# A change to a kernel

A Trainium2 kernel in Tile. Each change is traced through the code before it is run; then its result is given, and at the end why.

## The inputs

From the reference program:

~~~python
D_MODEL = 1024
BATCH = 1
SEQ = 1024
DEPTH = 1
DEC_BATCH = 8
DEC_SEQ = 8
PAST_LEN = 1024
PAGE_SIZE = 128
HEAD_DIM = 64
N_HEADS = D_MODEL // HEAD_DIM
N_KV_HEADS = 4
GQA_GROUP = N_HEADS // N_KV_HEADS
ATTN_W = N_HEADS * HEAD_DIM
KV_W = N_KV_HEADS * HEAD_DIM
WINDOW = 128
BLOCK = 128
CHUNK = 128
GMLP_CH = 128
GMLP_GROUPS = 6
GMLP_W = GMLP_GROUPS * GMLP_CH
D_FF = 2816
CONV_W = 3
EPS = 1e-5
NEG = -1e30
IN_SIZES = (ATTN_W, KV_W, KV_W, GMLP_W, GMLP_W, D_MODEL, D_MODEL)
IN_COLS = ATTN_W + 2 * KV_W + 2 * GMLP_W + 2 * D_MODEL
kernel_name = 'hybrid_swa_sink_gmlp_convffn_step'
_drawn_inputs = setup_inputs
def setup_inputs(seed: int = 0) -> dict:
    key = jax.random.key(seed)
    ks = jax.random.split(key, 24)
    f32 = jnp.float32
    def nrm(k, shape, scale):
        return jax.random.normal(k, shape, f32) * scale
    win_buf = min(WINDOW, PAST_LEN)
    return {
        'x_prompt': nrm(ks[0], (BATCH, SEQ, D_MODEL), 1.0),
        'x_sample': nrm(ks[1], (DEC_BATCH, DEC_SEQ, D_MODEL), 1.0),
        'cache_win_k': nrm(ks[2], (DEPTH, DEC_BATCH, win_buf, N_KV_HEADS, HEAD_DIM), 1.0),
        'cache_win_v': nrm(ks[3], (DEPTH, DEC_BATCH, win_buf, N_KV_HEADS, HEAD_DIM), 1.0),
        'state_conv': nrm(ks[4], (DEPTH, DEC_BATCH, CONV_W - 1, 2 * D_FF), 1.0),
        'norm_mix': 1.0 + nrm(ks[5], (DEPTH, D_MODEL), 0.02),
        'w_in': nrm(ks[6], (DEPTH, D_MODEL, IN_COLS), D_MODEL ** -0.5),
        'sinks': nrm(ks[7], (DEPTH, N_HEADS), 1.0),
        'gmlp_ln_g': 1.0 + nrm(ks[8], (DEPTH, GMLP_W), 0.02),
        'gmlp_ln_b': nrm(ks[9], (DEPTH, GMLP_W), 0.02),
        'gmlp_ws': nrm(ks[10], (DEPTH, GMLP_GROUPS, CHUNK, CHUNK), CHUNK ** -0.5),
        'gmlp_bs': 1.0 + nrm(ks[11], (DEPTH, GMLP_GROUPS, CHUNK), 0.05),
        'w_branch_attn': nrm(ks[12], (DEPTH, ATTN_W, D_MODEL), ATTN_W ** -0.5),
        'w_branch_gmlp': nrm(ks[13], (DEPTH, GMLP_W, D_MODEL), GMLP_W ** -0.5),
        'w_out': nrm(ks[14], (DEPTH, D_MODEL, D_MODEL), D_MODEL ** -0.5),
        'norm_ffn': 1.0 + nrm(ks[15], (DEPTH, D_MODEL), 0.02),
        'w_up': nrm(ks[16], (DEPTH, D_MODEL, 2 * D_FF), D_MODEL ** -0.5),
        'conv_w': nrm(ks[17], (DEPTH, CONV_W, 2 * D_FF), CONV_W ** -0.5),
        'conv_b': nrm(ks[18], (DEPTH, 2 * D_FF), 0.02),
        'w_down': nrm(ks[19], (DEPTH, D_FF, D_MODEL), D_FF ** -0.5),
        'norm_final': 1.0 + nrm(ks[20], (D_MODEL,), 0.02),
    }
def setup_inputs(seed=0):
    import zlib
    import numpy as np
    out = dict(_drawn_inputs(seed))
    spreads = {}
    factors = {'sinks': 24.316,
     'gmlp_ln_g': 24.417,
     'gmlp_ln_b': 24.312,
     'gmlp_bs': 3.139,
     'norm_ffn': 2.866,
     'conv_b': 3.838,
     'norm_final': 25.734}
    for name, (base, spread) in spreads.items():
        noise = np.random.default_rng([zlib.crc32(name.encode()), seed]).standard_normal(out[name].shape)
        drawn = base * np.exp(spread * noise) if base else spread * noise
        out[name] = __import__('jax').numpy.asarray(drawn.astype(out[name].dtype))
    for name, factor in factors.items():
        out[name] = (out[name] * factor).astype(out[name].dtype)
    return out
~~~

## The kernel

This version passes the check below. Parts that the changes do not touch are left out, as marked.

~~~python
from contextlib import ExitStack
import concourse.bass as bass
import concourse.tile as tile
from concourse import mybir
F32 = mybir.dt.float32
F32R = mybir.dt.float32r
I32 = mybir.dt.int32
AF = mybir.ActivationFunctionType
ALU = mybir.AluOpType
AX = mybir.AxisListType
PSUM = bass.MemoryType.PSUM
DRAM = bass.MemoryType.DRAM
P = 128
D = 1024
KD = 8
NS = 64
NPR = 1024
T = NS + NPR
HT = T // 2
NKV = 4
NH = 16
NG = 6
GW = 768
# ... lines 24 to 28 left out
def layer(tc, a):
    nc = tc.nc
    V, S, G, PE = nc.vector, nc.scalar, nc.gpsimd, nc.tensor
    def split(hi, lo, src, pin=False):
        for x in (S.copy(hi, src), V.tensor_sub(lo, src, hi.bitcast(F32))):
            if pin:
                tc.keep_in_program_order(x)
    def scale_split(hi, lo, src, by):
        S.activation(hi, src, AF.Copy, scale=by)
        V.scalar_tensor_tensor(lo, src, by, hi.bitcast(F32), ALU.mult, ALU.subtract)
    with ExitStack() as top:
        dram = top.enter_context(tc.tile_pool(name="dram", bufs=1, space=DRAM))
        x1d = [dram.tile([P, T], F32, name=f"x1d_{c}") for c in range(KD)]
        zd = [[dram.tile([P, 594], F32, name=f"zd_{f}_{e}") for e in range(2)] for f in range(FEW)]
        td = [dram.tile([P, 7, HT], F32, name=f"td_{i}") for i in range(NFF // 2)]
        cst = top.enter_context(tc.tile_pool(name="cst", bufs=1))
# ... lines 45 to 51 left out
        S.copy(warm, eps)
        gains = cst.tile([P, 3, KD], F32, name="c_gains")
        nc.scalar.dma_start(gains, a["gains"])
        ones = cst.tile([P, P], F32, name="c_ones")
        V.memset(ones, 1.0)
        ident = cst.tile([P, P], F32, name="c_ident")
        class Weights:
            def __init__(self, pool, raws, slots):
                self.pool, self.raws = pool, raws
                self.rings, self.n_slot, self.left = [(pool, slots)], 0, None
# ... lines 62 to 68 stand in the diff
            def add_pair(self, a_, b_, spread=False):
                if spread:
                    self.in_place.add(len(self.items))
                self.units += [(len(self.items), j) for j in (SPREAD if spread else range(7))]
                self.items.append(((a_, b_), KD, None))
            def add_own(self, load, src):
                self.units.append((len(self.items), "own"))
                self.items.append(((load,), 4, src))
            def add_pre(self, src, k):
                self.units.append((len(self.items), "pre"))
                self.items.append(((None,), k, src))
            def slot(self, pairs=False):
                rings = self.rings if pairs else self.rings[:1]
                at = self.n_slot % sum(n for _, n in rings) if pairs else 0
# ... lines 83 to 87 left out
            def half(self, pairs):
                if self.left is None or self.left[0] != pairs:
# ... lines 90 to 92 left out
                _, h, l = self.left
# ... lines 94 to 100 left out
                    t = self.pool.tile([P, KD, P], F32, name="wraw", bufs=self.raws)[:, 0:k]
                self.last = nc.sync.dma_start(t, src)
                return t
            def load(self, upto):
                while self.loaded < min(upto, len(self.items)):
                    srcs, k, _ = self.items[self.loaded]
                    ts = []
                    if srcs[0] is None:
                        srcs = ()
                    elif callable(srcs[0]):
                        ts.append(srcs[0]())
                        srcs = ()
                    for src in srcs:
                        t = self.pool.tile([P, KD, P], F32, name="wraw", bufs=self.raws)
                        self.last = nc.sync.dma_start(t[:, 0:k, :], src[:, 0:k, :])
                        ts.append(t)
                    self.raw[self.loaded] = ts
                    self.loaded += 1
            def start(self, places):
                for i, place in enumerate(places):
                    self.raw[i] = [self.pool.tile([P, KD, P], F32, name="wraw", bufs=self.raws)]
                self.loaded = self.emitted = self.used = len(places)
                self.first = places
            def load_part(self, i, lo, hi):
                self.last = nc.sync.dma_start(self.raw[i][0][:, lo:hi], self.items[i][0][0][:, lo:hi])
            def split_part(self, i, lo, hi):
                h, l = self.first[i]
                split(h[:, lo:hi], l[:, lo:hi], self.raw[i][0][:, lo:hi])
                if hi == KD:
                    self.raw.pop(i)
            def total(self, name):
                if name not in self.sums:
                    ta, tb = self.raw[self.units[self.emitted][0]]
# ... lines 134 to 136 left out
                    if name in ("s2", "s4") and self.units[self.emitted][0] in self.in_place:
                        t = x
                    else:
                        t = self.sm.tile([P, 4, P], F32, name="ws", bufs=2)
# ... lines 141 to 143 left out
            def emit(self, upto):
                while self.emitted < min(upto, len(self.units)):
                    i, j = self.units[self.emitted]
                    _, k, dest = self.items[i]
                    if j not in ("own", "pre") and dest and not dest[0]():
                        break
                    self.load(i + 1)
                    t = self.raw[i][0] if j != "pre" else None
                    if j == "pre":
                        h, l = self.slot() if k > 4 else self.half(True)
                        for e, to in enumerate((h, l)):
                            self.last = nc.sync.dma_start(to[:, 0:k].bitcast(F32), dest[:, e])
                    elif j == "own":
                        h, l = self.half(False)
                        split(h, l, dest(t))
# ... lines 159 to 164 stand in the diff
                        split(h[:, 0:k], l[:, 0:k], t[:, 0:k, :])
                    else:
                        h, l = self.half(j != "half")
                        src = t[:, 0:k, :]
                        if j != "half":
                            tb = self.raw[i][1]
                            src = (lambda: t[:, 0:4], lambda: self.total("s1"),
                                   lambda: self.total("s2"), lambda: self.total("s4"),
                                   lambda: self.total("s3"), lambda: t[:, 4:8],
                                   lambda: tb[:, 4:8])[j]()
                        split(h, l, src)
                    self.made[self.emitted] = (h, l)
                    self.emitted += 1
                    if self.emitted == len(self.units) or self.units[self.emitted][0] != i:
                        self.raw.pop(i)
                        self.sums = {}
            def get(self, ahead=1, loads=3):
# ... lines 182 to 189 left out
                return self.made.pop(u)
        def mm3(ps, chunks, w, hs, k0, k1, nk):
            wh, wl = w
            for k in range(k0, k1):
                ah, al = hs[k]
                for i, (u, v) in enumerate(((wh, ah), (wh, al), (wl, ah))):
                    for lo, c0, c1 in chunks:
                        PE.matmul(ps[:, lo:lo + c1 - c0], u[:, k, :], v[:, c0:c1],
                                  start=(k == 0 and i == 0), stop=(k == nk - 1 and i == 2))
        W = Weights(top.enter_context(tc.tile_pool(name="wp", bufs=2)), 4, 4)
        W.sm = top.enter_context(tc.tile_pool(name="sm", bufs=2))
# ... lines 201 to 203 left out
        def right(stack, name, bufs=1):
            return stack.enter_context(tc.tile_pool(name=name, bufs=bufs, side="right", reuse_waits="tile"))
        def combine(t4, b11, b12, b21, b22, eng=G):
            eng.tensor_sub(t4[:, 0], b11, b12)
            eng.tensor_sub(t4[:, 2], b22, b12)
            V.scalar_tensor_tensor(t4[:, 1], t4[:, 2], -1.0, b11, ALU.mult, ALU.subtract)
            V.scalar_tensor_tensor(t4[:, 3], t4[:, 1], -1.0, b21, ALU.mult, ALU.subtract)
        def wt(i):
            return a["wt"][i].rearrange("p (k c) -> p k c", c=P)
        class Chain:
            def __init__(self, g, tx, ps, keeps, places, spread=False):
                self.g, self.n2, self.tx = g, (288, 256)[g], tx[g]
                self.ps, self.keeps, self.places, self.spread = ps, keeps, places, spread
                self.bank, self.kept = {}, {}
            def keep(self, name, src, by=1.0):
# ... lines 219 to 221 left out
                else:
                    S.activation(t, src, AF.Copy, scale=by)
                self.kept[name] = t
            def put(self, e, half, op, x, y):
                for to, lo, hi in self.places(e, half):
                    op(to, pick(x, to, lo, hi), pick(y, to, lo, hi))
            def product(self, j, w):
# ... lines 229 to 231 left out
                first = name not in self.bank
                if first:
                    self.bank[name] = self.ps.tile([P, 512], F32, name="st")[:, :self.n2]
                ps = self.bank[name]
                wh, wl = w
                for kk in range(4):
                    th, tl = (x[:, (0, 1, 2, 6, 3, 5, 4)[j]] for x in self.tx[kk])
                    for i, (u, v) in enumerate(((wh, th), (wh, tl), (wl, th))):
                        PE.matmul(ps, u[:, kk, :], v, start=first and kk + i == 0,
                                  stop=kk == 3 and i == 2, skip_group_check=True)
# ... lines 242 to 246 left out
                elif j == 2:
                    self.keep("u", ps)
                    if self.spread:
                        G.tensor_sub(kept["n"], kept["n"], kept["u"])
                        self.put(1, 1, G.tensor_sub, kept["n"], kept["5"])
                elif j == 3:
                    self.put(0, 1, V.tensor_add, kept["u"], ps)
                elif j == 4:
                    self.keep("n", ps, -1.0)
                    if not self.spread:
                        self.put(1, 1, G.tensor_sub, kept["n"], kept["5"])
                elif j == 5:
                    self.put(0, 0, V.tensor_add, kept["1"], ps)
                elif self.spread:
                    for to, lo, hi in self.places(1, 0):
                        V.scalar_tensor_tensor(to, pick(ps, to, lo, hi), -1.0, pick(kept["u"], to, lo, hi),
                                               ALU.mult, ALU.subtract)
                else:
                    for to, lo, hi in self.places(1, 0):
                        S.activation(to, pick(ps, to, lo, hi), AF.Copy, scale=-1.0)
# ... lines 267 to 269 left out
        groups = [dict(g=0, n=576, off=0, soff=NS, base=192, mbase=448, blk0=0,
                       chunks=[(192, 0, 320), (512, 320, 576)],
                       toks=[("s", 0), *((i, NS + P * i) for i in range(4))]),
                  dict(g=1, n=512, off=576, soff=0, base=0, mbase=0, blk0=4,
                       chunks=[(0, 0, 512)], toks=[(4 + i, P * i) for i in range(4)])]
# ... lines 275 to 278 left out
        vsd = dr("vsd", [NS, 256])
        qsd = dr("qsd", [P, KD, NS])
# ... lines 281 to 283 left out
        vd = [dr(f"vd{i}", [P, NKV, P]) for i in range(7)]
        v3d = dr("v3d", [P, 256])
        dvd = [None, *(dr(f"dvd{i}", [P, NKV, P]) for i in range(1, 8))]
        gvd = {name: dr(f"gvd{name}", [P, GW]) for gr in groups for name, _ in gr["toks"]}
        vnd = [dr(f"vnd{gr['g']}", [P, NG, len(gr["toks"]), P]) for gr in groups]
        t1d = [dr(f"t1d{kk}", [P, 7, 256]) for kk in range(4)]
        sd_ = [[dr(f"sd{g}{c}", [P, n]) for c in range(NG)] for g, n in ((0, 576), (1, 512))]
        msd = [dr(f"msd{c}", [P, 576]) for c in range(KD)]
        upd = [[dr(f"upd{f}_{j}", [P, 2, 4, P]) for j in range(7)] for f in range(NPRE)]
# ... lines 293 to 298 left out
        with ExitStack() as ph1:
            c1 = ph1.enter_context(tc.tile_pool(name="c1", bufs=1))
# ... lines 301 to 305 left out
            def stage(n):
                return stg.tile([P, 576], F32, name="stg")[:, :n]
            late = {}
            def load_late():
# ... lines 310 to 316 left out
                w2 = c1.tile([NS, NG, NS], F32, name="c_wss")
                w2r = stg.tile([P, 576], F32, name="stg")[:NS, :NG * NS]
                nc.sync.dma_start(w2r, a["wss"])
                m2 = stg.tile([P, 576], F32, name="stg")[:NS, :NG * NS].bitcast(I32)
# ... lines 321 to 325 left out
            wide = {}
            def dest256(key, half):
                def ready():
                    return "pool" in wide and (key[1] == 0 or "again" in wide)
                def go():
                    if half == 0:
                        wide[key] = tuple(wide["pool"].tile([P, KD, 256], F32R, name=x, bufs=2)
                                          for x in ("w2h", "w2l"))
                    h, l = wide[key]
# ... lines 335 to 337 left out
            for key in (("gv", 0, 0), ("gv", 0, 1), ("v", 0), ("gv", 0, 2), ("gv", 1, 0), ("gv", 1, 1)):
                for i in range(2):
                    W.add(wt(V0 + i if key[0] == "v" else GV0 + 2 * key[2] + i), KD, dest256(key, i))
            for (kind, c, d), gs in seq:
                W.add_pair(wt(a_tiles[kind][0] + c), wt(a_tiles[kind][1] + d), len(gs) == 1)
            for c in range(8):
                W.add(a["wpb"][c].rearrange("p (k c) -> p k c", c=P), NG)
            for at in (PA0, PA0, WO0, WO0):
                for c in range(8):
                    W.add(wt(at + c), KD)
            order = [*range(FEW, 9), 0, *range(9, 15), 1, *range(15, NFF), 2]
            for f in range(NPRE):
                for j in SPREAD:
                    W.add_pre(upd[f][j], 4)
            early = set(range(NPRE, FEW))
            for f in [*range(NPRE, FEW), *order]:
                W.add_pair(wt(UP0 + f), wt(UP0 + NFF + f), f in early)
# ... lines 355 to 360 left out
            def dn_unit(j, i):
                wp_, wq = wt(DN0 + half_p[i]), wt(DN0 + half_q[i])
                def a22():
                    t = own_tile("a22", i)
                    W.last = nc.sync.dma_start(t, wq[:, 4:8])
                    return t
                def first(t):
                    V.tensor_add(own_tile("s3", i), t[:, 0:4], t[:, 4:8])
                    return t[:, 0:4]
                def add(to, x, y):
                    tc.keep_in_program_order(V.tensor_add(to, x, y))
                    return to
                none = lambda: None
                return {5: (lambda: W.raw_part(wq[:, 0:4]), lambda t: t),
                        0: (lambda: W.raw_part(wp_), first),
# ... lines 376 to 378 left out
                        1: (lambda: W.raw_part(wp_[:, 4:8]), lambda t: add(t, t, own["a22", i])),
                        3: (lambda: W.raw_part(wq[:, 0:4]), lambda t: add(t, t, own["s2", i]))}[j]
            for j in DN_ORDER:
                for i in range(NFF // 2):
                    W.add_own(*dn_unit(j, i))
            rstg = [c1.tile([P, len(gr["toks"])], F32, name=f"rst{gr['g']}") for gr in groups]
            lnst = c1.tile([P, 9, 3, 6], F32, name="lnst")
            pso = ExitStack()
            psa = pso.enter_context(tc.tile_pool(name="psa", bufs=7, space=PSUM))
            def bank():
                return psa.tile([P, 512], F32, name="st")
# ... lines 390 to 397 stand in the diff
                acc, n, toks = rsg[g], groups[g]["n"], groups[g]["toks"]
                for lo, hi in ((0, 320), (320, n)) if g == 0 else ((0, n),):
                    ps = bank()
                    for i, (name, at) in enumerate(toks):
                        m = NS if name == "s" else P
                        if lo <= at < hi:
                            PE.matmul(ps[:, at - lo:at - lo + m], rstg[g][0:m, i:i + 1].to_broadcast([m, P]),
                                      ident[0:m, 0:m], start=True, stop=True)
                    S.copy(acc[:, lo:hi], ps[:, 0:hi - lo])
            pa0, hs0o, th0, xro = ExitStack(), ExitStack(), ExitStack(), ExitStack()
            gvp = pa0.enter_context(tc.tile_pool(name="gvp", bufs=4))
            hp1 = pa0.enter_context(tc.tile_pool(name="hs1", bufs=1))
            wide["pool"] = pa0.enter_context(tc.tile_pool(name="wide", bufs=2))
            hp0 = right(hs0o, "hs0")
            rsg = [pool.tile([P, gr["n"]], F32, name=f"rs{gr['g']}") for gr, pool in zip(groups, (c1, hp1))]
            hs = [[], []]
            def h_of(g, k, x):
                n = groups[g]["n"]
                hh, hl = ((hp0, hp1)[g].tile([P, n], F32R, name=f"h{y}{k}") for y in "hl")
                for s in (slice(0, 320), slice(320, n)) if k == g == 0 else (slice(0, n),):
                    scale_split(hh[:, s], hl[:, s], x[:, s], gains[:, 0, k:k + 1])
                hs[g].append((hh, hl))
            def mm_tok(ps, g, lo, w, k):
                (ah, al), (wh, wl) = hs[g][k], w
# ... lines 422 to 456 stand in the diff
                if key in (("v", 1), ("gv", 1, 2)):
                    wide[key] = wide[key[0], 0, *key[2:]]
# ... lines 459 to 471 stand in the diff
            for _ in range(9):
                PE.matmul(idle[:, 0:P], ones, ones, start=True, stop=True)
            xk = [hp0.tile([P, 576], F32, name=f"x{k}") for k in range(KD)]
            places = [dest256(("gv", 0, 0), i)[1]() for i in range(2)]
            W.start([p[2:] for p in places])
            toks0 = groups[0]["toks"]
            nc.sync.dma_start(xk[0][:, 0:320], a["xt"][0:P, 0:320])
            for x, parts in enumerate((((0, 0, 2), (1, 0, 2)), (), ((0, 2, 4), (1, 2, 4)),
                                       ((0, 4, KD),), ((1, 4, KD),), (), (), ())):
                for part in parts:
                    W.load_part(*part)
                if x:
                    dma = load_x(groups[0], x, xk[x])
                else:
                    nc.sync.dma_start(xk[0][:, 320:576], a["xt"][0:P, 320:576])
            ps5 = [bank()[:, :256] for _ in toks0]
            for k, x in enumerate(xk):
                for part in ([(0, 0, 2), (1, 0, 2)], [], [(0, 2, 4), (1, 2, 4)], [],
# ... lines 490 to 495 stand in the diff
            W.load(5)
            W.emit(4)
            for k, x in enumerate(xk):
                S.activation(x, x, AF.Square)
                if k:
                    V.tensor_add(rsg[0], xk[0] if k == 1 else rsg[0], x)
            with tc.issue_after(dma.ins):
                load_late()
            def first_out():
                stats_tok(0)
                for i in range(len(toks0)):
                    gv_out(0, i, 0, ps5[i])
            def x_job(k):
                def go():
                    x = stage(512)
# ... lines 511 to 519 left out
            tokens(0, ("gv", 0, 1), lambda i, ps: gv_out(0, i, 1, ps), jobs, first_out)
            tokens(0, ("v", 0), lambda i, ps: v_out(0, i, ps), jobs)
            stats_all(0)
            tokens(0, ("gv", 0, 2), lambda i, ps: gv_out(0, i, 2, ps), jobs)
# ... lines 524 to 533 left out
            def sums_of(g, kk):
                x_in(4 * g + kk + 1)
                n2, x = groups[g]["n"] // 2, xin.pop(4 * g + kk)
                for e in range(2):
                    k = kk + 4 * e
                    V.scalar_tensor_tensor(x[:, e], x[:, e], gains[:, 0, k:k + 1], rsg[g], ALU.mult, ALU.mult)
# ... lines 540 to 542 left out
            def t0_job(kk):
                def go():
                    first, t4, rest = sums_of(0, kk)
                    txa[0][kk] = th, tl = tuple(t0h.tile([P, 7, 288], F32R, name=f"t{y}{kk}") for y in "hl")
                    split(th[:, 0], tl[:, 0], first)
                    split(th[:, 1:5], tl[:, 1:5], t4)
                    split(th[:, 5:7], tl[:, 5:7], rest)
                return go
            def t1_job(kk):
                def go():
                    first, t4, rest = sums_of(1, kk)
                    nc.sync.dma_start(t1d[kk][:, 0], first)
# ... lines 555 to 561 left out
            wide["again"] = True
            W.emit(W.used + 2)
            for p3 in (2, 0, 1):
                tokens(1, ("gv", 1, p3), lambda i, ps: gv_out(1, i, p3, ps), jobs)
# ... lines 566 to 575 left out
            def t1_load(i):
                if i < len(t1_list):
                    kk, lo, hi = t1_list[i]
                    x = t1_raw[i] = stage(512).rearrange("p (h c) -> p h c", h=2)[:, :hi - lo]
                    nc.sync.dma_start(x, t1d[kk][:, lo:hi])
            def t1_split(i):
                def go():
                    kk, lo, hi = t1_list[i]
                    th, tl = (t[:, lo:hi] for t in txa[1][kk])
                    x = t1_raw.pop(i)
                    tc.keep_in_program_order(S.copy(th, x))
                    V.tensor_sub(tl, x, th.bitcast(F32))
                    t1_load(i + 3)
                return go
            t1_all = [t1_split(i) for i in range(len(t1_list))]
            jobs = [lambda: [t1_load(i) for i in range(3)], none, none] + [
                lambda i=i: [go() for go in t1_all[i:i + 2]] for i in (0, 2)] + t1_all[4:]
            lno = ExitStack()
            def ln_scale(g):
# ... lines 595 to 602 stand in the diff
            def ln_job(g, i):
                def go():
                    if "lnp" not in late:
                        lnp = late["lnp"] = poola("ln", 1, lno)
                        for x in ("lng", "lnb"):
                            late[x] = lnp.tile([P, GW], F32, name=x)
# ... lines 609 to 631 stand in the diff
                lno.close()
                mp = late["mp"] = poola("mix", 1, mxo)
                for x in ("wst", "bsb"):
                    late[x] = mp.tile([P, NG, P], F32, name=x)
                    nc.sync.dma_start(late[x], a[x])
                G.affine_select(late["wst"], late["wst"], [[0, NG], [1, P]], ALU.is_ge, 0.0, base=0,
                                channel_multiplier=-1)
            def mix_samples():
                mp = late["mp"]
                late["sm"] = mp.tile([P, NG, NS], F32, name="sm")
                ps = psa.tile([P, 512], F32, name="mx", bufs=1)
                for c in range(NG):
                    if c % 3 == 0:
                        v = stage(3 * P)[:NS].rearrange("p (c k) -> p c k", c=3)
                        nc.sync.dma_start(v, vnd[0][0:NS, c:c + 3, 0])
                    PE.matmul(ps[:, NS * c:NS * c + NS], v[:, c % 3], late["wss"][:, c, :], start=True, stop=True)
                V.tensor_add(late["sm"].rearrange("p c (b t) -> p c b t", t=8),
                             ps[:, 0:NG * NS].rearrange("p (c b t) -> p c b t", c=NG, t=8),
                             late["bsb"][:, :, None, 0:8].to_broadcast([P, NG, 8, 8]))
            mixin = {}
            def mix_load(i):
                if i < 2 * NG:
# ... lines 654 to 656 left out
                    nc.sync.dma_start(vn, vnd[g][:, c, 1 - g:5 - g])
                    gu = stage(n)
                    nc.sync.dma_start(gu, gud[c][:, gr["off"]:gr["off"] + n])
                    mixin[i] = vn, gu
            def mix_job(g, c):
                def go():
# ... lines 663 to 665 left out
                    vn, gu = mixin.pop(NG * g + c)
                    t, bsc = stage(n), late["bsb"][:, c:c + 1, :]
                    if has_s:
                        V.tensor_mul(t[:, 0:NS], late["sm"][:, c], gu[:, 0:NS])
                    ps = psa.tile([P, 512], F32, name="mx", bufs=1)
                    for i in range(4):
                        PE.matmul(ps[:, P * i:P * i + P], vn[:, i], late["wst"][:, c, :],
# ... lines 673 to 680 left out
            def a_finish(pair, g, zs):
                kind, c, d = pair
                off, n = groups[g]["off"], groups[g]["n"]
                for e, (x, z) in enumerate(zip((c, d), zs)):
                    if kind == "q":
                        S.activation(z, z, AF.Copy, scale=0.125)
# ... lines 687 to 692 left out
                        if g == 0:
                            nc.sync.dma_start(qsd[:, x], z[:, 0:NS])
                        continue
                    if kind == "k":
                        q = late["qk"].tile([P, 2, 576], F32R, name="q", bufs=2)[:, :, :n]
                        split(q[:, 0], q[:, 1], z)
                        nc.sync.dma_start(kd[x][:, :, off:off + n], q.bitcast(F32))
                        if g == 0:
                            nc.sync.dma_start(a["ksn"][:, x], z[:, 0:NS])
# ... lines 702 to 704 left out
                    if kind == "gu":
                        S.activation(z, z, AF.Gelu_apprx_tanh)
                    elif kind == "g":
                        S.activation(z, z, AF.Sigmoid)
                    to = {"gu": gud, "g": sgd[e]}[kind][x]
                    nc.sync.dma_start(to[:, off:off + n], z)
# ... lines 711 to 713 left out
            def load_s(g, c):
                if c < NG:
                    s_raw[c] = stage(groups[g]["n"])
                    nc.sync.dma_start(s_raw[c], sd_[g][c])
            def split_s(g, pool, c, pin=False):
                x = pool.tile([P, 2, groups[g]["n"]], F32R, name=f"s{g}{c}")
                split(x[:, 0], x[:, 1], s_raw.pop(c), pin)
                ss[g].append((x[:, 0], x[:, 1]))
            def prepare_samples():
# ... lines 723 to 725 left out
                def samples():
                    smp["qs"] = qs = sq.tile([P, 2, 8, 2, 4, 8], F32, name="qs")
                    smp["kn"] = sq.tile([P, 2, NS], F32, name="kn")
                    smp["vs"] = sq.tile([NS, 2 * P], F32, name="vs")
                    smp["m"] = sp.tile([P, P + 4 * NS], I32, name="msamp")
                    G.memset(qs, 0.0)
                    f = stage(KD * NS).rearrange("p (c t) -> p c t", t=NS)
                    for to, src in ((f, qsd), (smp["kn"], a["ksn"]), (smp["vs"], vsd), (smp["m"], a["msamp"])):
                        nc.sync.dma_start(to, src)
                    for c in range(KD):
                        kv = c // 2
                        r = 64 * (kv % 2)
                        for par in range(2):
                            G.tensor_copy(qs[r:r + 64, kv // 2, :, kv % 2, 2 * (c % 2) + par, :],
                                          f[64 * par:64 * par + 64, c].rearrange("p (b t) -> p b t", t=8))
                def cache(name, src, i):
                    def go():
                        t = sp.tile([P, 8, P], F32, name="cache", bufs=3)
                        nc.sync.dma_start(t, a[src][i])
                        smp[name].append(t)
# ... lines 746 to 758 left out
            def operands(gr, kv):
                def go():
                    if kv == NKV:
# ... lines 762 to 765 left out
                    at, nk = ((NS, 512), (448, 640))[g]
# ... lines 767 to 775 left out
            def prepare(gr):
# ... lines 777 to 780 left out
                gr["vst"], gr["dvst"] = {}, {}
                def value(name, src, i):
                    def go():
                        t = gr[name][i] = vp.tile([P, NKV, P], F32R, name=f"{name}{i}")
# ... lines 785 to 787 left out
                return [operands(gr, 0)] * (1 - g) + [value("vst", vd, vs[0])] + [
                    x for i in range(len(ds)) for x in (
                        [value("vst", vd, vs[i])] * (i > 0) + [value("dvst", dvd, ds[i])])] + [operands(gr, 1)]
            done, prep, qko = [], [], ExitStack()
            late["qk"] = poola("qk", 1, qko)
            for at, (pair, gs) in enumerate(seq):
# ... lines 794 to 805 left out
                for j in range(7):
                    w = W.get(3, 1 if j < 4 else 4 if at == len(seq) - 1 else 2)
                    for ch in chains:
                        ch.product(j, w)
                    if done:
                        done.pop(0)()
# ... lines 812 to 821 left out
            psp = ph1.enter_context(tc.tile_pool(name="psp", bufs=1, space=PSUM, reuse_waits="tile"))
# ... lines 823 to 827 left out
            actp.append(bo[0].enter_context(tc.tile_pool(name="act0", bufs=1, reuse_waits="tile")))
# ... lines 829 to 856 left out
                            V.tensor_mul(t, t, st["ps"][:, base:base + n])
# ... lines 858 to 883 left out
            def attention(gr, pieces):
                g, n, off, soff = gr["g"], gr["n"], gr["off"], gr["soff"]
                has_s = soff > 0
                act, kst, vst, dvst, qt = actp[g], *(gr[x] for x in ("kst", "vst", "dvst", "qt"))
# ... lines 888 to 899 left out
                if has_s:
# ... lines 901 to 935 left out
                    def tr_s(kc):
                        s2 = st[kc]
                        pt, pn = psp.tile([P, 512], F32, name="pt"), psp.tile([P, 512], F32, name="po")
# ... lines 939 to 946 left out
                    def pv_s(kc):
                        pts, vc = st[kc], smp["vc"][kc]
                        po = psp.tile([P, 512], F32, name="po")
                        PE.matmul(po, vs[:, kc * P:kc * P + P], pts[0:NS, 512:1024], start=True, stop=False,
                                  skip_group_check=True)
                        for b in range(8):
                            s = slice(64 * b, 64 * b + 64)
                            PE.matmul(po[:, s], vc[:, b, :], pts[:, s], start=False, stop=b == 7,
                                      skip_group_check=True)
                        for kv in (2 * kc, 2 * kc + 1):
                            of = sp.tile([P, 2, NS], F32, name="of", bufs=2)
# ... lines 958 to 977 left out
                with tc.tile_pool(name=f"at{g}", bufs=1) as ap:
# ... lines 979 to 1014 left out
                    def tr_p(kv, i):
                        s = st.pop((kv, i))
                        pt = psp.tile([P, 512], F32, name="pt")
# ... lines 1018 to 1041 left out
                        of = ap.tile([P, 2, P], F32, name="of", bufs=2)
# ... lines 1043 to 1229 left out
        def t_upto(loads, splits):
            for n in range(len(ts["raw"]), min(loads, 7 * (NFF // 2))):
                j, i = DN_ORDER[n // (NFF // 2)], n % (NFF // 2)
                raw = dnp["t"].tile([P, HT], F32, name="traw", bufs=4)
# ... lines 1234 to 1240 left out
        def pool2(name, bufs, **kw):
            return ph2.enter_context(tc.tile_pool(name=name, bufs=bufs, reuse_waits="tile", **kw))
# ... lines 1243 to 1247 left out
            ps, rt = psu.tile([P, 512], F32, name="st"), up.tile([P, 4], F32, name="rt", bufs=1)
# ... lines 1249 to 1254 left out
            rs = psu.tile([P, 512], F32, name="st")
# ... lines 1256 to 1259 left out
        def t1_pieces(rs_last):
# ... lines 1261 to 1266 left out
            def first(kk):
# ... lines 1268 to 1347 left out
        later, held = [], {}
# ... lines 1349 to 1374 left out
        for at, f in enumerate(order):
# ... lines 1376 to 1397 left out
        with ExitStack() as ph3:
            def pool3(name, bufs, **kw):
                return ph3.enter_context(tc.tile_pool(name=name, bufs=bufs, reuse_waits="tile", **kw))
            NU = NFF // 2
            x1, acc = {}, []
# ... lines 1403 to 1423 left out
            def square(dh, th, m, e, first=False, add=True):
                lo, hi = spans[e]
                x, to = x1[dh, th][:, m, lo:hi], acc[th][:, lo:hi]
# ... lines 1427 to 1476 left out
            psd = ph3.enter_context(tc.tile_pool(name="psd", bufs=6, space=PSUM, reuse_waits="tile"))
            psl = ph3.enter_context(tc.tile_pool(name="psl", bufs=2, space=PSUM, reuse_waits="tile"))
            bank = [psd.tile([P, 512], F32, name="dn") for _ in range(6)]
# ... lines 1480 to 1501 left out
            for at, j in enumerate(DN_ORDER):
# ... lines 1503 to 1506 left out
                for lo, hi in blocks:
                    if at == 0:
                        if lo in (2, 5):
                            later.pop(0)()
                        if lo == 8:
# ... lines 1512 to 1516 left out
                            acc += [lp.tile([P, HT], F32, name=f"acc{th}") for th in range(2)]
# ... lines 1518 to 1556 left out
def layout(np, x_prompt, x_sample, cache_win_k, cache_win_v, state_conv, norm_mix, w_in, sinks,
# ... lines 1558 to 1583 left out
    ins["lng"] = np.tile(gmlp_ln_g[0][None], (P, 1))
    ins["lnb"] = np.tile(gmlp_ln_b[0][None], (P, 1))
# ... lines 1586 to 1589 left out
    same = (u[:, None] // 8 == u[None] // 8) & (u[:, None] % 8 <= u[None] % 8)
# ... lines 1591 to 1597 left out
    st = state_conv[0].reshape(8, 2, 44, P).transpose(3, 2, 0, 1)
# ... lines 1599 to 1626 left out
~~~

## The check

Each version is built for the chip and then run in the instruction-level simulator with its race detector on. The run must end, and the outputs must be finite and agree with the reference within bounds. A version can fail by a data race, a semaphore race, a deadlock, NaN or inf, wrong values, a read of memory that it has not written, or a refusal by the build. The simulator fills memory that was never written with NaN and refuses most reads of bytes that still belong to an earlier tile. Tile gives a tile its slot at its first write; tiles of one tag take their slots in the order in which the code first writes them, while other ready work may be reordered; a deadlock over slots is found when the kernel is built. The race detector takes semaphore waits and drains, with what follows from them, as order. Queue order serves between TensorE's matmuls and transposes, except in the row-tile case below; on another engine it does not order a compute instruction's write after an earlier compute instruction's read, whatever the distance. It also counts as data races, when nothing orders them, two engines on one PSUM bank and 32-partition quadrant, reads included; two matmuls from different row tiles of one tiling mode into one bank and quadrant; and two Pool instructions in which different Q7 cores both read or both write the same 16 partitions, the cores being counted from each operand's start partition. A wait on an engine's compute instruction covers its earlier compute instructions. Most reads of SBUF or PSUM bytes last written under another tensor's name are refused, padding included.

## Change 1, to the kernel above

~~~diff
--- before.py
+++ after.py
@@ -62,7 +62,7 @@
                 self.items, self.units, self.more = [], [], None
                 self.raw, self.made, self.sums = {}, {}, {}
                 self.loaded = self.emitted = self.used = 0
-                self.sm, self.in_place = None, set()
+                self.sm, self.in_place, self.seen = None, set(), []
             def add(self, src, k, dest=None):
                 self.units.append((len(self.items), "dest" if dest else "full" if k > 4 else "half"))
                 self.items.append(((src,), k, dest))
@@ -159,6 +159,8 @@
                     elif j == "dest":
                         h, l, hd, ld = dest[1]()
                         split(hd, ld, t[:, 0:k, :])
+                        if i > 3:
+                            self.seen.append(t)
                     elif j == "full":
                         self.left = None
                         h, l = self.slot()
@@ -390,8 +392,9 @@
             def stats_tok(g):
                 acc = rsg[g]
                 pt = bank()[:, :len(groups[g]["toks"])]
-                for i, (_, lo) in enumerate(groups[g]["toks"]):
-                    PE.matmul(pt[:, i:i + 1], acc[:, lo:lo + P], ones[:, 0:1], start=True, stop=True)
+                for i, (name, lo) in enumerate(groups[g]["toks"]):
+                    for r, m in ((0, NS), (64, NS)) if name == "s" else ((0, P),):
+                        PE.matmul(pt[r:r + m, i:i + 1], acc[:, lo:lo + m], ones[:, 0:1], start=True, stop=True)
                 S.activation(rstg[g], pt, AF.Sqrt, bias=eps, scale=1.0 / D)
                 V.reciprocal(rstg[g], rstg[g])
             def stats_all(g):
@@ -422,35 +425,49 @@
                 for i, (u, v) in enumerate(((ah, wh), (ah, wl), (al, wh))):
                     PE.matmul(ps, u[:, lo:lo + P], v[:, k, :], start=k + i == 0,
                               stop=k == KD - 1 and i == 2)
+            hsf = hp0.tile([P, KD, NS], F32, name="hsf")
+            def samples_tile():
+                ps, raw = bank()[:, :P], [W.seen.pop(0) for _ in range(2)]
+                for k in range(KD):
+                    for e in range(2):
+                        PE.matmul(ps[64 * e:64 * e + 64], hsf[:, k], raw[e][:, k], start=k == 0, stop=k == KD - 1,
+                                  skip_group_check=True)
+                return ps
+            def s_out(key, ps):
+                v = gvp.tile([P, 256], F32, name="gv")[:, 0:P]
+                S.activation(v, ps, AF.Copy if key[0] == "v" else AF.Gelu_apprx_tanh, scale=rstg[0][:, 0:1])
+                for e in range(2):
+                    x = v[64 * e:64 * e + 64]
+                    if key[0] == "v":
+                        nc.sync.dma_start(vsd[:, P * e:P * e + P], x)
+                        nc.sync.dma_start(a["vsn"].rearrange("b t c -> (b t) c")[:, P * e:P * e + P], x)
+                    else:
+                        c = 256 * key[2] + P * e
+                        nc.sync.dma_start(gvd["s"][0:NS, c:c + P], x)
             def v_out(g, i, ps):
                 name = groups[g]["toks"][i][0]
                 v = gvp.tile([P, 256], F32, name="gv")
                 S.activation(v, ps, AF.Copy, scale=rstg[g][:, i:i + 1])
-                if name == "s":
-                    nc.sync.dma_start(vsd, v[0:NS])
-                    for b in range(8):
-                        nc.sync.dma_start(a["vsn"][b], v[8 * b:8 * b + 8])
-                else:
-                    if name == 4:
-                        late["v"] = gvp.tile([P, 256], F32, name="gv")
-                        nc.sync.dma_start(late["v"], v3d)
-                    for to, x in ((vd, v), (dvd, None)):
-                        if x is None and name:
-                            x = gvp.tile([P, 256], F32, name="gv")
-                            V.tensor_sub(x, v, late["v"])
-                        if x is not None and name < len(to):
-                            t = gvp.tile([P, NKV, P], F32R, name="vst", bufs=2)
-                            split(t[:, :, 0:64], t[:, :, 64:128], x.rearrange("p (h d) -> p h d", d=64))
-                            nc.sync.dma_start(to[name], t.bitcast(F32))
-                    late["v"] = v
-                    if name == 3:
-                        nc.sync.dma_start(v3d, v)
+                if name == 4:
+                    late["v"] = gvp.tile([P, 256], F32, name="gv")
+                    nc.sync.dma_start(late["v"], v3d)
+                for to, x in ((vd, v), (dvd, None)):
+                    if x is None and name:
+                        x = gvp.tile([P, 256], F32, name="gv")
+                        V.tensor_sub(x, v, late["v"])
+                    if x is not None and name < len(to):
+                        t = gvp.tile([P, NKV, P], F32R, name="vst", bufs=2)
+                        split(t[:, :, 0:64], t[:, :, 64:128], x.rearrange("p (h d) -> p h d", d=64))
+                        nc.sync.dma_start(to[name], t.bitcast(F32))
+                late["v"] = v
+                if name == 3:
+                    nc.sync.dma_start(v3d, v)
                 if name == 7:
                     nc.sync.dma_start(a["vp"], v)
             def gv_out(g, i, p3, ps):
                 v = gvp.tile([P, 256], F32, name="gv")
                 S.activation(v, ps, AF.Gelu_apprx_tanh, scale=rstg[g][:, i:i + 1])
-                if g == 0:
+                if g == 0 and i:
                     V.bn_stats(lnst[:, i, p3], v)
                 nc.sync.dma_start(gvd[groups[g]["toks"][i][0]][:, 256 * p3:256 * p3 + 256], v)
             def tokens(g, key, out, jobs, between=None):
@@ -459,13 +476,16 @@
                 else:
                     W.get()
                     W.get()
-                for i, (_, lo) in enumerate(groups[g]["toks"]):
-                    ps = bank()[:, :256]
-                    for k in range(KD):
-                        mm_tok(ps, g, lo, wide[key], k)
-                    if between and i == 0:
-                        between()
-                    out(i, ps)
+                for i, (name, lo) in enumerate(groups[g]["toks"]):
+                    if name == "s" and key[-1] != 1:
+                        s_out(key, samples_tile())
+                    else:
+                        ps = bank()[:, :256]
+                        for k in range(KD):
+                            mm_tok(ps, g, lo, wide[key], k)
+                        if between and i == 0:
+                            between()
+                        out(i, ps)
                     if jobs:
                         jobs.pop(0)()
             idle = bank()
@@ -490,6 +510,7 @@
                              [(0, 4, KD), (1, 4, KD)], [], [], [])[k]:
                     W.split_part(*part)
                 h_of(0, k, x)
+                G.tensor_scalar(hsf[:, k], x[:, 0:NS], gains[:, 0, k:k + 1], None, ALU.mult)
                 for kx in () if k == 0 else (0, 1) if k == 1 else (k,):
                     for i, (_, lo) in enumerate(toks0):
                         mm_tok(ps5[i], 0, lo, wide["gv", 0, 0], kx)
@@ -595,8 +616,11 @@
                 n = len(groups[g]["toks"])
                 mv = late["lnp"].tile([P, 5, 2], F32, name="mv", bufs=2)[:, 0:n]
                 sd, mr = (late[x][:, 5 * g:5 * g + n] for x in ("sd", "mr"))
+                if g == 0:
+                    G.memset(mv[:, 0], 1.0)
                 for t in range(n):
-                    V.bn_aggr(mv[:, t], lnst[:, 5 * g + t, 0:3 - g])
+                    m = P if g or t else NS
+                    V.bn_aggr(mv[0:m, t], lnst[0:m, 5 * g + t, 0:2 if g or t == 0 else 3])
                 S.activation(sd, mv[:, :, 1], AF.Sqrt, bias=eps)
                 V.reciprocal(sd, sd)
                 V.scalar_tensor_tensor(mr, mv[:, :, 0], -1.0, sd, ALU.mult, ALU.mult)
@@ -609,23 +633,25 @@
                             nc.sync.dma_start(late[x], a[x])
                         for x in ("sd", "mr"):
                             late[x] = lnp.tile([P, 9], F32, name=x)
+                    for t, name in ((0, "s"),) * (g == i == 0) + ((5 + i, 4 + i),) * (g == 0 and i < 4):
+                        for e in range(2):
+                            m = P if t else NS
+                            x = stage(384)[0:m]
+                            nc.sync.dma_start(x, gvd[name][0:m, 384 * e:384 * e + 384])
+                            V.bn_stats(lnst[0:m, t, e], x)
                     if i == 0:
                         ln_scale(g)
-                    if g == 0 and i < 4:
-                        for e in range(2):
-                            x = stage(384)
-                            nc.sync.dma_start(x, gvd[groups[1]["toks"][i][0]][:, 384 * e:384 * e + 384])
-                            V.bn_stats(lnst[:, 5 + i, e], x)
                     lnp, name = late["lnp"], groups[g]["toks"][i][0]
-                    v = lnp.tile([P, GW], F32, name="v", bufs=2)
-                    nc.sync.dma_start(v, gvd[name])
-                    S.activation(v, v, AF.Identity, bias=late["mr"][:, 5 * g + i:5 * g + i + 1],
-                                 scale=late["sd"][:, 5 * g + i:5 * g + i + 1])
-                    V.tensor_mul(v, v, late["lng"])
-                    V.tensor_add(v, v, late["lnb"])
-                    nc.sync.dma_start(vnd[g][:, :, i], v.rearrange("p (g c) -> p g c", c=P))
+                    m = NS if name == "s" else P
+                    v = lnp.tile([P, GW], F32, name="v", bufs=2)[0:m]
+                    nc.sync.dma_start(v, gvd[name][0:m])
+                    S.activation(v, v, AF.Identity, bias=late["mr"][0:m, 5 * g + i:5 * g + i + 1],
+                                 scale=late["sd"][0:m, 5 * g + i:5 * g + i + 1])
+                    V.tensor_mul(v, v, late["lng"][0:m])
+                    V.tensor_add(v, v, late["lnb"][0:m])
+                    nc.sync.dma_start(vnd[g][0:m, :, i], v.rearrange("p (g c) -> p g c", c=P))
                     if name == "s":
-                        nc.sync.dma_start(a["gvs"], v[0:NS])
+                        nc.sync.dma_start(a["gvs"], v)
                 return go
             lns = [ln_job(gr["g"], i) for gr in groups for i in range(len(gr["toks"]))]
             def mix_first():
~~~

### Trace

1. The diff, hunk by hunk.
 - `Weights.__init__`: adds the Python list `seen`.
 - `emit`, `"dest"` branch: appends the raw `wraw` tile (4 slots) to `seen` for items above 3.
 - `stats_tok`: the sample column becomes two matmuls, into `pt[0:64]` and `pt[64:128]`.
 - New `hsf` [128, 8, 64] F32 in `hp0`; new `samples_tile`, using one `st` bank; new `s_out`.
 - `v_out`: loses its `"s"` branch. `gv_out`: `bn_stats` is skipped for i = 0 of g = 0.
 - `tokens`: sample rows go to `samples_tile` when `key[-1] != 1`.
 - The x loop: `G.tensor_scalar(hsf[:, k], ...)`.
 - `ln_scale`: memset of `mv[:, 0]`, and `bn_aggr` on m rows. `ln_job`: sample stats through `stage(384)`, then m-row work on `v`, `gvd`, `vnd` and `gvs`.

2. Which items land in `seen`? The keys queue as gv00 (items 0, 1), gv01 (2, 3), v (4, 5), gv02 (6, 7), gv10 (8, 9), gv11 (10, 11). `if i > 3` appends 4, 5, 6, 7, then 8 to 11. In group 0, `tokens` meets `"s"` with keys ("gv",0,1), whose last entry is 1 and takes the old path, then ("v",0) and ("gv",0,2), which call `samples_tile`. The first call pops 4, 5 and the second 6, 7. Each call follows two `W.get()`, which hand out exactly those units, so they have been emitted. Items 8 to 11 are appended and never popped, which is only Python state. gv00 stays on `ps5` with the old path.

3. Do the raw bytes still hold the weights when read? `split(hd, ld, t[:, 0:k, :])` only reads t, and the in-place sums concern pair items. The raw tile is popped from `W.raw`, but its release depends on all accessors, the later matmuls included.

4. Can that late read deadlock the four `wraw` slots? Item 8 reuses item 4's slot. With `loads=3`, its load may be written in the code before the sample matmul of v. The body of `get` is left out, so the worst case is taken: the load of 8 waits for that matmul. The matmul needs `hsf`, raws 4 and 5 and an `st` bank. Banks are freed by `gv_out`, which needs `rstg` and a `gv` slot; that slot is freed by output DMAs. None of these needs item 8. Its split is not emitted before then either: `ready` requires `"again" in wide`, set after group 0. For gv02, the loads of 10 and 11 wait on raws 6 and 7 in the same way, without a return edge. The chain is acyclic.

5. `hsf`: written by `G.tensor_scalar(hsf[:, k], x[:, 0:NS], gains[:, 0, k:k + 1], None, ALU.mult)` for k = 0, 3, 7 alike; all operands are SBUF F32 from partition 0, which suits Pool. x is squared in place afterwards by `S.activation(x, x, AF.Square)`; Tile tracks that write after the read. All eight slices exist before `samples_tile`. The growth is 2048 bytes per partition; the total cannot be formed, since several pools are left out. The operands `hs[0]` of gv02's old `mm_tok` live in `hp0` too.

6. `samples_tile` on the array: stationary `hsf[:, k]` is 128 x 64, moving `raw[e][:, k]` is 128 x 128, and the output is 64 rows at partition 0 or 64. Does the interleaving break accumulation? The e = 0 start clears the bank for quadrants 0 and 1, and e = 1 clears quadrants 2 and 3. The Trainium skill's PSUM page says that groups in different quadrants of one bank are independent. Both use K = 128, hence one row tile; different column tiles may share a bank on disjoint partitions. Both operands are F32, so no dtypes mix.

7. `stats_tok`: for the sample, `lo` = 0 and `acc[:, 0:64]` feeds both halves of column 0, so row 64 + r holds sample r's sum. All 128 rows of every column are written before the Sqrt reads `pt`. Each matmul is a complete group, so clearing bits in the bank harms nothing. The old rows 64 to 127 held the first prompt tokens, which have their own column 1. `stats_all` reads `rstg[g][0:m]` with m = 64 for the sample. Rows 64 to 127 of the gv00 and gv01 sample tiles now get another scale; those are the DRAM rows 64 to 127 of `gvd["s"]`, followed in step 10.

8. `s_out`: `v` is 128 x 128, and row 64e + r is sample r in columns 128e onwards, scaled by the duplicated statistic. `vsd[:, P*e:P*e+P]` takes [64, 128] for both e, which fills [64, 256]. The rearranged `vsn` replaces eight writes of [8, 256]; `(b t)` gives row 8b + t, as before. For gv02, c is 512 and 640. Column halves match V0 + e and GV0 + 4 + e.

9. `v_out` and `gv_out`: `v_out` is now reached only for prompt tokens; names 0, 3, 4 and 7 keep their former statements. `gv_out` fills `lnst[:, 1..4, 0..2]`, and i = 0 no longer does.

10. Who fills `lnst[:, 0]` before `bn_aggr`? At g = i = 0, `((0, "s"),) * (g == i == 0)` runs first with m = 64, e = 0 and 1, from `gvd["s"][0:64, 0:768]`. Columns 0 to 511 come from `gv_out` and 512 to 767 from `s_out`, so every byte is written. The same job then handles (5, 4); jobs 1 to 3 handle 6, 7 and 8. `ln_scale(0)` follows the sample stats in code. The slice ends parse as `2 if g or t == 0 else 3`: t = 0 reads two entries of 384, t = 1 to 4 read three of 256, and g = 1 reads two. That agrees with the writers, and the group-1 entries precede `ln_scale(1)`.

11. Are rows 64 to 127 of `mv[:, 0]` read unwritten? Sqrt and reciprocal read all 128. `G.memset(mv[:, 0], 1.0)` covers both values there, and `bn_aggr` overwrites rows 0 to 63 under a tracked dependency. They come out finite.

12. Unwritten DRAM: rows 64 and up of `vnd[0][:, :, 0]` and of the last third of `gvd["s"]`. The printed readers take `vnd[0][0:NS, c:c+3, 0]`, `vnd[g][:, c, 1 - g:5 - g]` (tokens 1 to 4 for g = 0) and `gvd[name][0:m]`. None touches those rows. `gvs` receives the 64-row `v`.

13. The extra `stage(384)` tiles in job 0 number two. Each is loaded, read by `bn_stats` and freed, so one free slot suffices.

14. Weighing: no fault was found. The riskiest new access is the late read of `raw[e][:, k]`, with later `wraw` loads queued behind it; the `ready` condition and the accessor-based release close it. What remains is the unformed space total and the hidden body of `get`. The forecast is a pass.

Verdict before the run: it passes the check (chance of passing: 80 in 100).

### Result

The version passed the check. It also gave the right result on a Trainium2 chip.

## Why change 1 passed

A near version deadlocked:

~~~text
DeadlockException: Deadlock detected!
Tile st_567 (needed by I-568, InstMatmult from kernel.py::396) is waiting for a slot of tag 'st' (without tag= or offset=, a tile's tag is its name) of pool 'psa' (bufs=7); all of that tag's slots are held by st_286, st_287, st_288, st_289, st_290, st_518, st_542.
Tile w2h_724 (needed by I-726, InstTensorCopy from kernel.py::33) is waiting for a slot of tag 'w2h' (without tag= or offset=, a tile's tag is its name) of pool 'wide' (bufs=2); all of that tag's slots are held by w2h_463, w2h_510.
[cut]
~~~

From that version to this one:

~~~diff
--- before.py
+++ after.py
@@ -160,5 +160,6 @@
                         h, l, hd, ld = dest[1]()
                         split(hd, ld, t[:, 0:k, :])
-                        self.seen.append(t)
+                        if i > 3:
+                            self.seen.append(t)
                     elif j == "full":
                         self.left = None
@@ -477,14 +478,12 @@
                     W.get()
                 for i, (name, lo) in enumerate(groups[g]["toks"]):
-                    if name == "s":
-                        first = samples_tile()
+                    if name == "s" and key[-1] != 1:
+                        s_out(key, samples_tile())
                     else:
                         ps = bank()[:, :256]
                         for k in range(KD):
                             mm_tok(ps, g, lo, wide[key], k)
-                        if between and i == 1 - g:
+                        if between and i == 0:
                             between()
-                        if i == 1 - g == 1:
-                            s_out(key, first)
                         out(i, ps)
                     if jobs:
@@ -512,4 +511,5 @@
                     W.split_part(*part)
                 h_of(0, k, x)
+                G.tensor_scalar(hsf[:, k], x[:, 0:NS], gains[:, 0, k:k + 1], None, ALU.mult)
                 for kx in () if k == 0 else (0, 1) if k == 1 else (k,):
                     for i, (_, lo) in enumerate(toks0):
@@ -518,5 +518,4 @@
             W.emit(4)
             for k, x in enumerate(xk):
-                G.tensor_scalar(hsf[:, k], x[:, 0:NS], gains[:, 0, k:k + 1], None, ALU.mult)
                 S.activation(x, x, AF.Square)
                 if k:
~~~

Slots of tag `st` are the tight place: `bufs=7`. At the first `tokens` call of group 0, `ps5 = [bank()[:, :256] for _ in toks0]` already holds five. Those are released only after `gv_out(0, i, 0, ps5[i])`, which needs `rstg`; `first_out` calls `stats_tok(0)` first, and that takes one more bank, `pt`.

In this version the sample of ("gv",0,1) keeps the old path, and `if between and i == 0:` calls `first_out` after a single bank: 5 + 1 + 1 = 7. The kernel before the change had the same count.

The near version took a bank in `first = samples_tile()` at i = 0 and another for token 1, then ran `between` at `i == 1 - g`, that is i = 1: 5 + 2 + 1 = 8. Its message lists seven holders: five consecutive ids, st_286 to st_290, fitting `ps5`, then st_518 and st_542, fitting the two tiles. By line position the waiting st_567 is `pt`, needed by the matmul in `stats_tok`. No holder can be released, since the evacuation behind each waits for `rstg`. The w2h wait is likely a consequence. That all seven slots of the tag were held is in the message, and that a deadlock over slots is found at the build is in the check; the chip pass is of this version only.

The trace in hindsight. Step 4 came nearest to the deciding place: it noted "Banks are freed by `gv_out`, which needs `rstg`", but concluded "The chain is acyclic" without counting that `stats_tok` itself takes a bank to make `rstg`: 5 + 1 + 1 = 7 of 7. Step 14 named the `wraw` reads as riskiest, while the `st` tag had no slot to spare.

Step 4 rested on the left-out body of `get`, and step 5 on left-out pool totals; the pass settles both doubts for this version, as build and simulator accepted it and the chip gave the right result. Steps 6, 7 and 10 recount correctly.

To carry over. When a change adds or moves PSUM tiles ahead of a callback that must itself take a bank before earlier banks can be evacuated, count the tiles of that tag live at the callback, its own included, against `bufs`.
